# Two-layer trunk with delta-rule, retention, mLSTM branches and feed-forward

A Trainium2 kernel in Tile, and a series of changes to it. Each change is traced through the code, then its result is given.

Each of two layers projects 256 prefill and 32 sample tokens, runs a delta-rule, a retention and an mLSTM branch, mixes them through gates, and applies layer norm, a feed-forward block and a second layer norm. TensorE multiplies operands split into a high and a low part (`mm3`) into PSUM tiles of the tags `px` and `pm`; VectorE, ScalarE and GpSimd work on SBUF tiles, and large ones share the slots of tag `B`. A `Filler` spreads the matmuls of a gate or input projection over other stages, and `later` holds state updates that `tick` issues one at a time. `finish` normalises a branch output in place and returns `rest`, which transposes it and multiplies it into its gate tile. Data dependencies between tiles order the engines, and a tile's slot is given at its first write.

## The inputs

The reference program's inputs, by name, type and shape:

~~~text
x_prompt: float32 [1, 256, 1024]
x_sample: float32 [8, 4, 1024]
state_dn_conv: float32 [2, 8, 3, 1536]
state_dn_S: float32 [2, 8, 4, 128, 128]
state_ret_R: float32 [2, 8, 4, 128, 128]
state_ml_C: float32 [2, 8, 4, 128, 128]
state_ml_n: float32 [2, 8, 4, 128]
state_ml_m: float32 [2, 8, 4]
w_in: float32 [2, 1024, 9232]
dn_conv_w: float32 [2, 4, 1536]
dn_A_log: float32 [2, 4]
dn_dt_bias: float32 [2, 4]
dn_norm_w: float32 [2, 128]
ml_i_bias: float32 [2, 4]
ml_f_bias: float32 [2, 4]
ml_norm_w: float32 [2, 512]
w_br_a: float32 [2, 512, 1024]
w_br_b: float32 [2, 512, 1024]
w_br_c: float32 [2, 512, 1024]
w_out: float32 [2, 1024, 1024]
ln1_g: float32 [2, 1024]
ln1_b: float32 [2, 1024]
w_ff1: float32 [2, 1024, 4096]
w_ff2: float32 [2, 4096, 1024]
ln2_g: float32 [2, 1024]
ln2_b: float32 [2, 1024]
~~~

## The kernel

This version passes the check below. Parts that the changes do not touch are left out, as marked.

~~~python
from contextlib import nullcontext
import numpy as np
import concourse.bass as bass
import concourse.tile as tile
from concourse import mybir
from concourse._compat import with_exitstack
F32 = mybir.dt.float32
F32R = mybir.dt.float32r
BF16 = mybir.dt.bfloat16
I32 = mybir.dt.int32
AF = mybir.ActivationFunctionType
ALU = mybir.AluOpType
AX = mybir.AxisListType
PSUM = bass.MemoryType.PSUM
DRAM = bass.MemoryType.DRAM
AHEAD_IN = (0, 0, 0, 0, 1, 2, 3, 4, 5)
AHEAD_FF = (0, 0, 0, 0, 0, 0, 0, 0, 5)
GROUP = 3
FILL_C = (3, 3, 2, 3)
FILL_T = (12, 8, 8)
FILL_M = (4, 4, 4)
FILL_Q = (72, 8, 8, 2)
FILL_X = (8, 11, 10, 9, 8, 8, 10, 10, 9)
P = 128
D = 1024
T = 288
TP = 256
NB = 8
NS = 4
H = 4
L = 2
DFF = 4096
ALPHA = (2 * L) ** 0.25
LN_EPS = 1e-5
RMS_EPS = 1e-6
PAST = 2048
BIG = 1e30
SEG = {}
# ... lines 39 to 44 left out
CVW = 315
SB0 = 259
CONST = {}
_W = 0
# ... lines 49 to 54 left out
CONST_W = _W
def host_consts():
    c = np.zeros((P, CONST_W), np.float32)
    def put(n, a):
        o, s = CONST[n]
        c[:, o:o + s] = a
# ... lines 61 to 63 left out
    pos = np.concatenate([np.arange(TP), np.tile(PAST + np.arange(NS), NB)]).astype(np.float32)
# ... lines 65 to 98 left out
    for h in range(H):
        for cc in range(2):
            kd[:, cc * 4 + h] = np.exp((TP - 1 - cc * P - np.arange(P)) * lg[h]) * ks
    kd[:, 8] = np.exp((NS - 1 - tt) * lg[hh]) * ks
    put("kdec", kd)
    put("qdec", np.exp((tt + 1) * lg[hh])[:, None])
    sg = np.ones((P, 1))
    sg[32:64] = -1
# ... lines 107 to 112 left out
    put("cm16", (s // 16 == t // 16))
    put("gsel", s % 32 == np.arange(44)[None, :])
    r = np.arange(P)
    part, b2, t4 = r % 32 // 8, r % 8 // NS, r % NS
    stk = np.zeros((P, 10))
# ... lines 118 to 127 left out
    m[:, 2] = np.where(t < s, 0, BIG)
    m[:, 3] = np.where(s <= t, 0, BIG)
    m[:, 4] = np.where(le, 0, -BIG)
    m[:, 5] = np.where(same & (tt[None, :] < tt[:, None]), 0, BIG)
    m[:, 6] = np.where(le, 0, BIG)
    sel = np.zeros((P, 8), np.float32)
    for h in range(H):
        sel[h, h] = 1
        sel[32 + h, h] = 1
        sel[64 + h, 4 + h] = 1
        sel[96 + h, 4 + h] = 1
    lgam = [float(np.exp(NS * lg[h])) for h in range(H)]
    eye16 = np.tile(np.eye(16, dtype=np.float32).reshape(1, 256), (72, 1))
    return c, m.reshape(P, -1), sel, lgam, np.eye(P, dtype=np.float32), eye16
CHUNKS = ("dq", "dk", "dv", "z", "rq", "rk", "rv", "rg", "mq", "mk", "mv", "mo", "g")
CH0 = {}
_o = 0
# ... lines 145 to 147 left out
VECS = {}
_V = 0
# ... lines 150 to 153 left out
VEC_W = _V
def tiles_of(w, kt, cw):
    l, k, n = w.shape
    w = w.reshape(l, k // (kt * P), kt, P, n // cw, cw)
    return np.ascontiguousarray(w.transpose(0, 1, 4, 3, 2, 5)).reshape(l, k // (kt * P), n // cw, P, kt * cw)
def device_arrays(inp):
# ... lines 160 to 163 left out
    w = i["w_in"]
    cols = np.concatenate([np.arange(SEG[n], SEG[n] + (3072 if n == "g" else 512)) for n in CHUNKS])
    d["w_in"] = tiles_of(w[:, :, cols], 8, P)[:, 0]
    gw = np.concatenate([w[:, :, SEG[n]:SEG[n] + 4] for n in ("beta", "mf", "decay", "mi")]
# ... lines 168 to 171 left out
    d["w_out"] = tiles_of(i["w_out"], 8, P)[:, 0]
    d["w_ff1"] = tiles_of(i["w_ff1"], 8, P)[:, 0]
    d["w_ff2"] = tiles_of(i["w_ff2"], 8, P)
    d["cstate"] = np.ascontiguousarray(
# ... lines 176 to 182 left out
    def put(n, a):
        o, s = VECS[n]
        v[:, :, o:o + s] = a
# ... lines 186 to 202 left out
OUTS = (("y", (P, 8 * T)), ("o_conv", (L, P, 12 * 27)), ("p_S", (L, P, 512)), ("p_R", (L, P, 512)),
# ... lines 204 to 220 left out
def tile_trunk(ctx, tc, a):
    nc = tc.nc
    GAM4 = host_consts()[3]
    V, S, G, PE, SP = nc.vector, nc.scalar, nc.gpsimd, nc.tensor, nc.sync
    def pool(name, bufs, **k):
        return ctx.enter_context(tc.tile_pool(name=name, bufs=bufs, **k))
# ... lines 227 to 237 left out
    def nm(s):
        cnt[0] += 1
        return f"{s}_{cnt[0]}"
    def B(name, dt=F32):
        return bp.tile([P, 1260], dt, tag="B", name=nm(name))
    def u9(tl):
        return tl[:, :1152].rearrange("p (u s) -> p u s", s=P)
    def h4(tl):
        return tl[:, :1152].rearrange("p (h t) -> p h t", t=T)
    def HT(name, dt=F32):
        return hp.tile([P, 512], dt, tag="H", name=nm(name))
    def R(name, dt=F32):
        return rp.tile([P, T], dt, tag="R", name=nm(name))
    def PX(name):
        return pmx.tile([P, 512], F32, tag="px", name=nm(name))
    def PM(name):
        return pmm.tile([P, 512], F32, tag="pm", name=nm(name))
    def K(name, *shape, dt=F32, bufs=None):
        kw = {} if bufs is None else {"bufs": bufs}
        return kp.tile([P] + list(shape), dt, tag=name, name=nm(name), **kw)
    XF = xp.tile([P, 8, T], F32, tag="XF", name=nm("XF"))
    XH = xp.tile([P, 8, T + 2], F32R, tag="XH", name=nm("XH"))
    XL = xp.tile([P, 8, T + 2], F32R, tag="XL", name=nm("XL"))
    ones = cp.tile([P, P], F32, name="ones")
    V.memset(ones, 1.0 / 128.0)
    QM = [cp.tile([P, H, T], F32, name=f"QM{i}") for i in range(2)]
    for m_ in QM:
        G.memset(m_, 0.0)
    RB = cp.tile([P, T], F32R, name="RB")
    V.memset(RB.bitcast(F32), 0.0)
    vec = cp.tile([P, L, VEC_W], F32, name="vec")
    ident = cp.tile([P, P], F32, name="ident")
    cst = cp.tile([P, CONST_W], F32, name="cst")
    msk = cp.tile([P, 7, P], BF16, name="msk")
    selr = cp.tile([P, 8], F32, name="selr")
    sel = cp.tile([P, 8], F32R, name="sel")
    def C(n):
        o, s_ = CONST[n]
        return cst[:, o:o + s_]
    def VEC(l, n_, i, n=1):
        o = VECS[n_][0] + i
        return vec[:, l, o:o + n]
    def split(dst_h, dst_l, src, scale=None):
        if scale is None:
            S.copy(dst_h, src)
            V.tensor_tensor(dst_l, src, dst_h.bitcast(F32), op=ALU.subtract)
        else:
            S.activation(dst_h, src, AF.Copy, scale=scale)
            V.scalar_tensor_tensor(dst_l, src, scale, dst_h.bitcast(F32), op0=ALU.mult, op1=ALU.subtract)
    class Stream:
        def __init__(self, blocks, KT):
            self.blocks, self.KT, self.after = list(blocks), KT, None
            self.ready = []
        def get(self, where="W", parts=1):
            if not self.ready:
                KT = self.KT
                sw = 1024 // KT
                r = wp.tile([P, KT, sw], F32, tag="wr", name=nm("wr"))
                blk = self.blocks.pop(0).rearrange("p (k c) -> p k c", k=KT)
                ks = [slice(i * KT // parts, (i + 1) * KT // parts) for i in range(parts)]
                for k in ks:
                    SP.dma_start(r[:, k, :], blk[:, k, :])
                if where == "W":
                    hi = wp.tile([P, KT, sw], F32R, tag="wh", name=nm("wh"), bufs=3)
                    lo = wp.tile([P, KT, sw], F32R, tag="wl", name=nm("wl"), bufs=3)
                else:
                    hi, lo = (B(n_, F32R)[:, :1024].rearrange("p (k c) -> p k c", k=KT) for n_ in ("bh", "bl"))
                for k in ks:
                    S.copy(hi[:, k, :], r[:, k, :])
                    with nullcontext() if self.after is None else tc.issue_after(self.after):
                        V.tensor_tensor(lo[:, k, :], r[:, k, :], hi[:, k, :].bitcast(F32), op=ALU.subtract)
                self.ready = [(hi[:, :, q:q + P], lo[:, :, q:q + P]) for q in range(0, sw, P)]
            return self.ready.pop(0)
    def mm3(ps, hi, lo, xh, xl, start=True, stop=True):
        KT = len(xh)
        for k in range(KT):
            PE.matmul(ps, hi[:, k, :], xh[k], start=start and k == 0, stop=False)
            PE.matmul(ps, hi[:, k, :], xl[k], start=False, stop=False)
            PE.matmul(ps, lo[:, k, :], xh[k], start=False, stop=stop and k == KT - 1)
    def mm3_group(pss, tiles, xh, xl, ks=range(8)):
        for k in ks:
            for ps, (hi, lo) in zip(pss, tiles):
                PE.matmul(ps, hi[:, k, :], xh[k], start=k == 0, stop=False)
                PE.matmul(ps, hi[:, k, :], xl[k], start=False, stop=False)
                PE.matmul(ps, lo[:, k, :], xh[k], start=False, stop=k == 7)
    def rsqrt(out, x, shape):
# ... lines 324 to 336 left out
        V.scalar_tensor_tensor(out, u_, 1.875, y, op0=ALU.add, op1=ALU.mult)
    def bc(col, n):
        return col.unsqueeze(2).to_broadcast([col.shape[0], col.shape[1], n])
    def bcm(m, n):
        return m.unsqueeze(1).to_broadcast([P, n, m.shape[1]])
    GRP = ((0, 4), (4, 8), (8, 9))
    def transpose9(src_p, src_s, evac):
        for g, (u0, u1) in enumerate(GRP):
            ps = PX("tp")
            for u in range(u0, u1):
                src = src_p(u // 4, u % 4) if u < 8 else src_s
                PE.transpose(ps[:, (u - u0) * P:(u - u0 + 1) * P], src, ident)
            evac(u0, u1, ps[:, :(u1 - u0) * P].rearrange("p (u s) -> p u s", s=P))
# ... lines 350 to 359 left out
    def in_stream(l, seg, n):
        return Stream([a["w_in"][l, CH0[seg] + i] for i in range(n)], 8)
    def gate_weights(l):
        gw = R("gw")[:, :TP].rearrange("p (k c) -> p k c", k=8)
        SP.dma_start(gw.rearrange("p k c -> p (k c)"), a["w_gate"][l])
        return gw
    def prefetch_in(l):
        sk, sv = in_stream(l, "dk", 4), in_stream(l, "dv", 4)
        got, gw = [], []
        def at(f):
            if f == 2:
                gw.append(gate_weights(l))
            n = AHEAD_IN[f]
            while len(got) < n:
                got.append((sk if len(got) < 4 else sv).get("B"))
            return got[:GROUP], (got[GROUP:], sv, gw[0] if gw else None)
        return at
# ... lines 377 to 384 left out
    for l in range(L):
# ... lines 386 to 388 left out
        def tick(n=1):
            while later and n:
                later.pop(0)()
                n -= 1
        def proj(seg, fn, st=None, done=(), n=4):
            st = in_stream(l, seg, n) if st is None else st
            for j in range(n):
                if j < len(done):
                    fn(j, done[j])
                    continue
                hi, lo = st.get()
                ps = PM("pj")
                mm3(ps[:, :T], hi, lo, xh, xl)
                fn(j, ps[:, :T])
                tick()
        class Filler:
            def __init__(self, seg, ev):
                self.st, self.ev, self.j, self.k = in_stream(l, seg, 4), ev, 0, 0
                self.done = self.then = None
# ... lines 408 to 430 left out
        def paced(fill, ms, f):
            if not ms:
                return f()
            with tc.issue_after(pe_last[0].ins):
                ins = fill(0, ms)
            with tc.issue_after(ins.ins) if ins is not None else nullcontext():
                return f()
# ... lines 438 to 450 left out
        def silu_gate(seg, fill=False):
            ZG = h4(B("ZG"))
            def ev(j, ps):
                S.activation(ZG[:, j, :], ps, AF.Tanh, scale=0.5)
                V.scalar_tensor_tensor(ZG[:, j, :], ZG[:, j, :], 1.0, ps, op0=ALU.add, op1=ALU.mult)
            if fill:
                return ZG, Filler(seg, ev)
            proj(seg, ev)
            return ZG
        def tproj(seg, scale=None, fill=False):
            X_ = h4(B(seg))
            def ev(j, ps):
                if scale is None:
                    S.copy(X_[:, j, :], ps)
                else:
                    S.activation(X_[:, j, :], ps, AF.Copy, scale=scale)
            if fill:
                return X_, Filler(seg, ev)
            proj(seg, ev)
            return X_
        def sample_of(X_, name):
            s_ = K(name, H, 32, bufs=1)
            V.tensor_copy(s_, X_[:, :, TP:T])
            return s_.rearrange("p h t -> p (h t)")
        def rotary(X_):
            Y_ = h4(B("rot"))
            SP.dma_start(Y_[0:64], X_[64:128])
            SP.dma_start(Y_[64:128], X_[0:64])
            V.tensor_tensor(X_, X_, bcm(C("cos"), 4), op=ALU.mult)
            V.tensor_tensor(Y_, Y_, bcm(C("sin"), 4), op=ALU.mult)
            V.tensor_tensor(X_, X_, Y_, op=ALU.add)
            return X_
# ... lines 483 to 485 left out
        def conv_group(gi, seg, st=None, done=()):
            CV = B("CV")
# ... lines 488 to 492 left out
            def ev(j, ps):
                S.copy(cv[:, j, 3:SB0], ps[:, :TP])
                S.copy(cvs[:, j, :, 3:7], ps[:, TP:T].rearrange("p (b t) -> p b t", t=NS))
# ... lines 496 to 500 left out
            CO = B("CO")
# ... lines 502 to 515 left out
        GT = R("GT")
# ... lines 517 to 541 left out
        U = R("U")
        V.tensor_scalar(U, GT, C("sgn"), None, op0=ALU.mult)
        E_ = R("E")
# ... lines 545 to 560 left out
        CS = R("CS")
        V.tensor_tensor_scan(CS, C("rm"), U, 0.0, op0=ALU.mult, op1=ALU.add)
        Fr, gc = CS[32:36], CS[64:68]
        IT = R("IT")
# ... lines 565 to 576 left out
        LB = R("LB")
        def s84(ap):
            return ap[:, TP:T].rearrange("p (b t) -> p b t", t=NS)
# ... lines 580 to 615 left out
        DEC = K("DEC", 2, 32)
        V.tensor_scalar(DEC.rearrange("p i x -> p (i x)"), ps[:, :64], 128.0, None, op0=ALU.mult)
        COL = K("COL", 8, 9)
# ... lines 619 to 640 left out
        WX = K("WX", 2, H)
        S.activation(WX, ps[:, 2 * P:3 * P].rearrange("p (y x) -> p y x", x=32)[:, 1:3, 0:H], AF.Exp)
        EC = K("EC", 6, 9)
# ... lines 644 to 654 left out
        KP, KS = u9(B("KP")), u9(B("KS"))
        def ev_k(u0, u1, ps):
            S.activation(KS[:, u0:u1], ps, AF.Square)
            if u0 < 8:
                V.tensor_tensor(KP[:, u0:u1], ps, bc(egl[:, u0:u1], P), op=ALU.mult)
        transpose9(lambda c, h: co[:, h, c * P:(c + 1) * P], cs_, ev_k)
        V.tensor_reduce(ssqk[:, 1], KS, axis=AX.X, op=ALU.add)
# ... lines 662 to 670 left out
        def kt(u):
            return cs_ if u == 8 else co[:, u % 4, (u // 4) * P:(u // 4 + 1) * P]
# ... lines 673 to 675 left out
        transpose9(lambda c, h: co_v[:, h, c * P:(c + 1) * P], cs_v,
                   lambda u0, u1, ps: V.tensor_tensor(R9[:, u0:u1], ps, bc(hbr[:, u0:u1], P), op=ALU.mult))
        fill(FILL_T[2])
        co_q, cs_q = conv["dq"]
        QS = u9(B("QS"))
# ... lines 681 to 685 left out
        V.tensor_scalar(rqk[:, 0], rqk[:, 0], float(P) ** -0.5, None, op0=ALU.mult)
        def mm4(name, lhs, rhs, u0=0, u1=4):
            ps = PX(name)
            for u in range(u0, u1):
                pe_last[0] = PE.matmul(ps[:, (u - u0) * P:(u - u0 + 1) * P], lhs(u), rhs(u), start=True, stop=True)
            return ps[:, :(u1 - u0) * P].rearrange("p (u s) -> p u s", s=P)
        def rowmask(base, m, c, fresh_mask=True):
            ps = PX("rm")
            if m is not None:
                PE.matmul(ps, msk[:, 0, :], bcm(msk[:, m, :], 4), start=True, stop=False)
            for h in range(H):
                PE.matmul(ps[:, h * P:(h + 1) * P], sel[:, base + h:base + h + 1].to_broadcast([P, P]),
                          RB[:, c * P:(c + 1) * P], start=m is None and h == 0, stop=h == 3)
            return ps.rearrange("p (h t) -> p h t", t=P)
        def rowmask_s(base, m):
            ps = PX("rms")
            PE.matmul(ps[:, :P], msk[:, 0, :], msk[:, m, :], start=True, stop=False)
            for h in range(H):
                PE.matmul(ps[:, 32 * h:32 * h + 32], sel[:, base + h:base + h + 1].to_broadcast([P, P]),
                          RB[:, TP:T], start=False, stop=h == 3)
            return ps[:, :P]
        E2, E1 = u9(B("E2")), u9(B("E1"))
        egl1 = K("egl1", H)
        for c in range(2):
            ps = rowmask(0, 1, c)
            for h in range(H):
                S.activation(E2[:, 4 * c + h], ps[:, h, :], AF.Exp, bias=ngc[:, 4 * c + h:4 * c + h + 1])
            if c == 1:
                S.activation(egl1, ps[:, :, P - 1], AF.Exp)
            ps = rowmask(0, 2, c)
            for h in range(H):
                S.activation(E1[:, 4 * c + h], ps[:, h, :], AF.Exp, bias=gcol[:, 4 * c + h:4 * c + h + 1], scale=-1.0)
# ... lines 718 to 722 left out
        MM = E1
        for u0, u1 in GRP:
# ... lines 725 to 728 left out
            for u in range(u0, u1):
                V.scalar_tensor_tensor(MM[:, u], E1[:, u], br2[:, u:u + 1], ps[:, (u - u0) * P:(u - u0 + 1) * P],
                                       op0=ALU.mult, op1=ALU.mult)
        for c in range(2):
# ... lines 733 to 738 left out
        PT = E2
        md = dp.tile([P, 9, P], F32, tag=f"md{l}", name=f"md{l}")
        qd = dp.tile([8, 16, 9, 16], F32, tag=f"qd{l}", name=f"qd{l}")
        SP.dma_start(md, MM)
        MC = R("MC")[:, :256].rearrange("p (i j) -> p i j", j=16)
        XC = R("XC")[:, :256].rearrange("p (i j) -> p i j", j=16)
        SP.dma_start(XC[:72].rearrange("p i j -> p (i j)"), a["c_eye"])
        for b in range(8):
            SP.dma_start(MC[9 * b:9 * b + 9], md[16 * b:16 * b + 16, :, 16 * b:16 * b + 16].rearrange("i u j -> u i j"))
        TC = R("TC")
        for j in range(15):
            n = 15 - j
            tv = TC[:72, :n * (j + 1)].rearrange("p (i j) -> p i j", j=j + 1)
            V.tensor_tensor(tv, MC[:72, j + 1:16, j:j + 1].to_broadcast([72, n, j + 1]),
                            XC[:72, j:j + 1, 0:j + 1].to_broadcast([72, n, j + 1]), op=ALU.mult)
            V.tensor_tensor(XC[:72, j + 1:16, 0:j + 1], XC[:72, j + 1:16, 0:j + 1], tv, op=ALU.subtract)
        for b in range(8):
            SP.dma_start(qd[b].rearrange("i u j -> u i j"), XC[9 * b:9 * b + 9])
        qc = R("qc")[:, :144].rearrange("p (u j) -> p u j", j=16)
        SP.dma_start(qc, qd.rearrange("b i u j -> (b i) u j"))
        E32 = B("E32")[:, :1024].rearrange("p (u s) -> p u s", s=P)
        V.tensor_tensor(E32, MM[:, :8], bcm(C("m32"), 8), op=ALU.mult)
        E128 = MM
        V.tensor_tensor(E128[:, :8], MM[:, :8], bcm(C("m128"), 8), op=ALU.mult)
        def qmask(qs_ap, i):
            m_ = QM[i]
            V.tensor_copy(m_.rearrange("p h (b w) -> p h b w", w=36)[:, :, :, 0:NS],
                          qs_ap.rearrange("p (h b t) -> p h b t", h=H, b=NB))
            return m_
        def load_state(name, q, w=P):
            t_ = B("S")[:, :8 * w]
            SP.dma_start(t_, a[name][l, q])
            return t_.rearrange("p (i v) -> p i v", v=w)
        def cross(ps, qm, st, q, w=P):
            for i in range(8):
                b, h = 2 * q + i // 4, i % 4
                PE.matmul(ps[32 * h:32 * h + 32, :w], qm[:, h, 32 * b:32 * b + 32], st[:, i, :],
                          start=b == 0, stop=b == NB - 1, tile_position=(0, 32 * h))
        def stack(src, side, w=None):
            x = HT("sx")
            S.copy(x.rearrange("p (a r s) -> p a r s", r=4, s=8),
                   src.rearrange("p (a s) -> p a s", s=8).unsqueeze(2).to_broadcast([P, 16, 4, 8]))
            ps = PX("stk")
            for h in range(H):
                PE.transpose(ps[:, h * P:(h + 1) * P], x[:, h * P:(h + 1) * P], ident)
            hi, xb = HT("sh", F32R), HT("sb")
            c_, b_ = C("stk")[:, 2 * side:2 * side + 1], C("stk")[:, 2 * side + 1:2 * side + 2]
            if w is None:
                S.copy(hi, ps)
                S.activation(xb, ps, AF.Copy, scale=b_)
            else:
                V.tensor_tensor(xb.rearrange("p (h s) -> p h s", s=P), ps.rearrange("p (h s) -> p h s", s=P), bc(w, P),
                                op=ALU.mult)
                S.copy(hi, xb)
                S.activation(xb, xb, AF.Copy, scale=b_)
            V.scalar_tensor_tensor(hi, hi.bitcast(F32), c_, xb, op0=ALU.mult, op1=ALU.add)
            return hi
        def kexp(src):
            return stack(src, 0).rearrange("p (h k) -> p h k", h=H)
        def vexp(src, w):
            v_ = stack(src, 1, w).rearrange("p (h v) -> p h v", h=H)
            m_ = B("vx", F32R)[:, :1024].rearrange("p (h b v) -> p h b v", h=H, b=2)
            for b_ in range(2):
                S.activation(m_[:, :, b_, :], v_.bitcast(F32), AF.Copy, scale=C("stk")[:, 4 + b_:5 + b_])
            return m_
        def update(st, q, kx, vx, dec, out):
            st = st[:, :, :P]
            pre = not isinstance(dec, list)
            s4 = st.rearrange("p (b h) v -> p b h v", h=H)
            for hh in range(2):
                ps = PX("up")
                for h in (2 * hh, 2 * hh + 1):
                    o_ = ps[:, (h % 2) * TP:(h % 2) * TP + TP]
                    PE.matmul(o_, kx[32 * q:32 * q + 32, h, :], vx[32 * q:32 * q + 32, h].rearrange("p b v -> p (b v)"),
                              start=True, stop=True, tile_position=(32 * q, 0))
                pv = ps.rearrange("p (h b v) -> p b h v", b=2, v=P)
                for h in (2 * hh, 2 * hh + 1):
                    if not pre:
                        V.scalar_tensor_tensor(s4[:, :, h, :], s4[:, :, h, :], dec[h], pv[:, :, h % 2, :],
                                               op0=ALU.mult, op1=ALU.add)
                        continue
                    for b in range(2):
                        i = 8 * q + 4 * b + h
                        V.scalar_tensor_tensor(s4[:, b, h, :], s4[:, b, h, :], dec[:, i:i + 1], pv[:, b, h % 2, :],
                                               op0=ALU.mult, op1=ALU.add)
            SP.dma_start(out[l, q].rearrange("p (i v) -> p i v", v=P), st)
        OBs = [None] * 3
        def finish(OT, sig, gate, w, bi, u0, u1):
            n = u1 - u0
            O_ = OT[:, u0:u1]
            OB = OBs[bi] = gate
            ss = K(f"fss{n}", n)
            sq = u9(B("sq"))[:, :n] if n > 1 else K("sq1", 1, P)
            S.activation(sq, O_, AF.Square)
            V.tensor_reduce(ss, sq, axis=AX.X, op=ALU.add)
            if sig is not None:
                V.tensor_tensor(ss, ss, sig[:, u0:u1], op=ALU.mult)
                V.tensor_tensor(ss, ss, sig[:, u0:u1], op=ALU.mult)
            V.tensor_scalar(ss, ss, 1.0 / P, RMS_EPS, op0=ALU.mult, op1=ALU.add)
            r_ = K(f"fr{n}", n)
            rsqrt(r_, ss, [n])
            if sig is not None:
                V.tensor_tensor(r_, r_, sig[:, u0:u1], op=ALU.mult)
            V.tensor_scalar(r_, r_, 0.5, None, op0=ALU.mult)
            V.tensor_tensor(O_, O_, bc(r_, P), op=ALU.mult)
            def rest():
                for c in ((0, 1) if n > 1 else (2,)):
                    ps = PX("tp")
                    if c < 2:
                        for h in range(H):
                            PE.transpose(ps[:, h * P:(h + 1) * P], OT[:, 4 * c + h], ident)
                        sl = slice(c * P, (c + 1) * P)
                        p_ = ps.rearrange("p (h t) -> p h t", t=P)
                    else:
                        PE.transpose(ps[:, :P], OT[:, 8], ident)
                        sl = slice(TP, T)
                        p_ = ps[:, :P].rearrange("p (h t) -> p h t", t=32)
                    if w is not None:
                        V.scalar_tensor_tensor(OB[:, :, sl], p_, w, gate[:, :, sl], op0=ALU.mult, op1=ALU.mult)
                    else:
                        V.tensor_tensor(OB[:, :, sl], p_, gate[:, :, sl], op=ALU.mult)
            return rest
# ... lines 861 to 863 left out
        RK = u9(B("RK"))
        transpose9(lambda c, h: rk[:, h, c * P:(c + 1) * P], rks,
                   lambda u0, u1, ps: V.tensor_tensor(RK[:, u0:u1], ps, bc(C("kdec")[:, u0:u1], P), op=ALU.mult))
        def blocks3(kt, ks, qt, qs, evac):
            for i, (s_, t_) in enumerate(((0, 0), (1, 1), (0, 1))):
                evac(i, mm4("sc", lambda u: kt[:, u, s_ * P:(s_ + 1) * P], lambda u: qt[:, u, t_ * P:(t_ + 1) * P]))
            ps = PX("scs")
            PE.matmul(ps[:, :P], ks, qs, start=True, stop=True)
            evac(3, ps[:, :P].unsqueeze(1))
        RP = [HT("RP").rearrange("p (u s) -> p u s", s=P) for _ in range(3)] + [K("RPs", 1, P)]
        rmask = [C("rdiag"), C("rdiag"), C("roff"), C("rsam")]
        blocks3(rk, rks, rq, rqs, lambda i, ps: V.tensor_tensor(
            RP[i], ps, rmask[i].rearrange("p (u s) -> p u s", s=P), op=ALU.mult))
        RV = u9(B("RV"))
        transpose9(lambda c, h: rv[:, h, c * P:(c + 1) * P], rvs, lambda u0, u1, ps: S.copy(RV[:, u0:u1], ps))
        qm = qmask(rqs, 0)
        vx, kx = vexp(rvs, C("stk")[:, 6:10]), kexp(rks)
        OR = u9(B("OR"))
        ps = mm4("o0", lambda u: RP[0][:, u], lambda u: RV[:, u])
        S.copy(OR[:, 0:4], ps)
        ps = PX("o1")
        for h in range(H):
            PE.matmul(ps[:, h * P:(h + 1) * P], RP[2][:, h], RV[:, h], start=True, stop=False)
            PE.matmul(ps[:, h * P:(h + 1) * P], RP[1][:, h], RV[:, 4 + h], start=False, stop=True)
        S.copy(OR[:, 4:8], ps.rearrange("p (u s) -> p u s", s=P))
        gg, fill = silu_gate("rg", True)
        fin_rp = finish(OR, None, gg, None, 1, 0, 8)
        ps = PX("R2")
        for h in range(H):
            for c in range(2):
                PE.matmul(ps[:, h * P:(h + 1) * P], RK[:, 4 * c + h], RV[:, 4 * c + h], start=c == 0, stop=c == 1)
        ro = HT("ro").rearrange("p (u s) -> p u s", s=P)
        S.copy(ro, ps.rearrange("p (u s) -> p u s", s=P))
        G.dma_start(a["p_R"][l], ro.rearrange("p h v -> p (h v)"))
        fill(8)
        ps = PX("rcr")
        for q in range(4):
            st = load_state("state_ret_R", q)
            cross(ps, qm, st, q)
            later.append(lambda st=st, q=q, kx=kx, vx=vx: update(st, q, kx, vx, GAM4, a["s_R"]))
        t2 = K("smp", P, bufs=3)
        S.activation(t2, ps[:, :P], AF.Copy, scale=C("qdec"))
        ps = PX("ros")
        PE.matmul(ps[:, :P], RP[3][:, 0], RV[:, 8], start=True, stop=True)
        V.tensor_tensor(OR[:, 8], t2, ps[:, :P], op=ALU.add)
        fill(32)
        zg, fill = silu_gate("z", True)
        zfill = fill
        mq, fill.then = tproj("mq", fill=True)
        fill(0, FILL_Q[0])
        fin_rp()
        fin_r = finish(OR, None, gg, None, 1, 8, 9)
        QL = u9(B("QL"))
        V.tensor_tensor(QL.rearrange("p u (k j) -> p u k j", j=16), qc.unsqueeze(2).to_broadcast([P, 9, 8, 16]),
                        C("cm16").rearrange("p (k j) -> p k j", j=16).unsqueeze(1).to_broadcast([P, 9, 8, 16]),
                        op=ALU.mult)
        Q16 = u9(B("Q16"))
        V.transpose(Q16, QL)
        Wt = E32
        for c in range(2):
            u0, u1 = 4 * c, 4 * c + 4
            ps = mm4("W", lambda u: E32[:, u], lambda u: Q16[:, u], u0, u1)
            S.copy(Wt[:, u0:u1], ps)
            ps = paced(fill, FILL_Q[1 + c], lambda: mm4("Q32", lambda u: QL[:, u], lambda u: Wt[:, u], u0, u1))
            V.tensor_tensor(Q16[:, u0:u1], Q16[:, u0:u1], ps, op=ALU.subtract)
        NT = E32
        for c in range(2):
            u0, u1 = 4 * c, 4 * c + 4
            ps = paced(fill, 0 if c else FILL_Q[3],
                       lambda: mm4("NT", lambda u: E128[:, u], lambda u: Q16[:, u], u0, u1))
            S.copy(NT[:, u0:u1], ps)
        def solve(c, R0):
# ... lines 936 to 940 left out
            X = V0
            for it in range(3):
# ... lines 943 to 946 left out
                X = Xn
            return X
        fin_r()
        OT = u9(B("OT"))
# ... lines 951 to 957 left out
        tmp = HT("tmp").rearrange("p (u s) -> p u s", s=P)
        V.tensor_tensor(tmp, ps, bc(be[:, 4:8], P), op=ALU.mult)
        V.tensor_tensor(R9[:, 4:8], R9[:, 4:8], tmp, op=ALU.subtract)
        ps = mm4("qS", lambda u: co_q[:, u, P:TP], lambda u: S1[:, u])
# ... lines 962 to 983 left out
        MK = u9(B("MK"))
        transpose9(lambda c, h: mk[:, h, c * P:(c + 1) * P], mks,
                   lambda u0, u1, ps: V.tensor_tensor(MK[:, u0:u1], ps, bc(ekw[:, u0:u1], P), op=ALU.mult))
        MP = [HT("MP").rearrange("p (u s) -> p u s", s=P) for _ in range(3)] + [K("MPs", 1, P)]
# ... lines 988 to 995 left out
        MV = B("MV")[:, :9 * W1].rearrange("p (u s) -> p u s", s=W1)
# ... lines 997 to 999 left out
        OM = u9(B("OM"))
        dn = K("dn", 9)
        def px3(name):
            return PX(name)[:, :3 * W1].rearrange("p (u s) -> p u s", s=W1)
# ... lines 1004 to 1020 left out
        def den_(u0, u1):
            S.activation(dn[:, u0:u1], dn[:, u0:u1], AF.Abs)
            V.tensor_tensor(dn[:, u0:u1], dn[:, u0:u1], emm[:, u0:u1], op=ALU.max)
            V.reciprocal(dn[:, u0:u1], dn[:, u0:u1])
# ... lines 1025 to 1032 left out
        for q in range(4):
            st = load_state("state_dn_S", q)
            sts.append(st)
            cross(psk, km, st, q)
            cross(psq, qm, st, q)
        t1 = K("smp", W1, bufs=3)[:, :P]
        V.tensor_scalar(t1, psk[:, :P], be[:, 8:9], None, op0=ALU.mult)
        V.tensor_tensor(R9[:, 8], R9[:, 8], t1, op=ALU.subtract)
        t2 = K("smp", W1, bufs=3)[:, :P]
        S.activation(t2, psq[:, :P], AF.Copy, scale=egc[:, 8:9])
        MG = h4(B("mgate"))
        def ev_mo(j, ps):
            S.activation(MG[:, j, :], ps, AF.Tanh, scale=0.5)
            V.tensor_scalar(MG[:, j, :], MG[:, j, :], 1.0, VEC(l, "mln", j), op0=ALU.add, op1=ALU.mult)
        st_mo = in_stream(l, "mo", 4)
        def mo_tile(j):
            hi, lo = st_mo.get()
            ps = PM("pj")
            mm3(ps[:, :T], hi, lo, xh, xl)
            ev_mo(j, ps[:, :T])
        mo_tile(0)
        ps = PX("Xs")
        PE.matmul(ps[:, :P], Q16[:, 8], R9[:, 8], start=True, stop=True)
        Xs = K("smp", W1, bufs=3)[:, :P]
        S.copy(Xs, ps[:, :P])
        mo_tile(1)
# ... lines 1059 to 1062 left out
        PE.matmul(ps[:, :P], R9[:, 8], Q16[:, 8], start=True, stop=True)
        XsT = K("smp", W1, bufs=3)[:, :P]
        V.tensor_copy(XsT, ps[:, :P])
        vx = vexp(XsT, WX[:, 0])
        fin_d = finish(OT, rqk[:, 0], zg, VEC(l, "dnn", 0), 0, 8, 9)
        mo_tile(2)
        mo_tile(3)
        fin_mp = finish(OM, dn, MG, None, 2, 0, 8)
        for q in range(4):
            later.append(lambda q=q: update(sts[q], q, kx, vx, DEC[:, 0], a["s_S"]))
        qm_m = qmask(mqs, 0)
        ps = PX("mcr")
        for q in range(4):
            st = load_state("state_ml_C", q, W1)
            cross(ps, qm_m, st, q, w=W1)
            later.append(lambda st=st, q=q: update(st, q, kx_m, vx_m, DEC[:, 1], a["s_C"]))
        t2 = K("smp", W1, bufs=3)
        S.activation(t2, ps[:, :W1], AF.Copy, scale=ews[:, 8:9])
        ps = PX("mos")
        PE.matmul(ps[:, :W1], MP[3][:, 0], MV[:, 8], start=True, stop=True)
        V.tensor_tensor(OM[:, 8], t2[:, :P], ps[:, :P], op=ALU.add)
        V.tensor_tensor(dn[:, 8:9], t2[:, P:W1], ps[:, P:W1], op=ALU.add)
        den_(8, 9)
        fin_m = finish(OM, dn, MG, None, 2, 8, 9)
        G.dma_start(a["o_m"][l], mo_[32:36, :])
        MG_ = [h4(B("mg")) for _ in range(2)]
        for n_, (bi, wn) in enumerate(((1, "w_br_b"), (0, "w_br_a"), (2, "w_br_c"))):
            TG = [h4(B("tg")) for _ in range(2)]
            st = Stream([a["w_in"][l, CH0["g"] + 8 * bi + i] for i in range(8)], 8)
            for j in range(8):
                hi, lo = st.get()
                ps = PM("pg")
                mm3(ps[:, :T], hi, lo, xh, xl)
                S.activation(TG[j // 4][:, j % 4, :], ps[:, :T], AF.Tanh, scale=0.5)
                if n_ == 0:
                    tick()
                    if j in (0, 1, 4):
                        {0: fin_d, 1: fin_mp, 4: fin_m}[j]()
            OH, OL = h4(B("OH", F32R)), h4(B("OL", F32R))
            split(OH, OL, OBs[bi])
            st = Stream([a[wn][l, i] for i in range(4)], 4)
            for j in range(8):
                hi, lo = st.get()
                ps = PM("br")
                mm3(ps[:, :T], hi, lo, [OH[:, k, :] for k in range(4)], [OL[:, k, :] for k in range(4)])
                gt = TG[j // 4][:, j % 4, :]
                mg = MG_[j // 4][:, j % 4, :]
                if n_ == 0:
                    V.scalar_tensor_tensor(mg, gt, 1.0, ps[:, :T], op0=ALU.add, op1=ALU.mult)
                else:
                    V.scalar_tensor_tensor(gt, gt, 1.0, ps[:, :T], op0=ALU.add, op1=ALU.mult)
                    V.tensor_tensor(mg, mg, gt, op=ALU.add)
        MH = [h4(B("mh", F32R)) for _ in range(2)]
        ML_ = [h4(B("ml", F32R)) for _ in range(2)]
        for f in range(8):
            split(MH[f // 4][:, f % 4, :], ML_[f // 4][:, f % 4, :], MG_[f // 4][:, f % 4, :], scale=0.5)
        def layer_norm(tiles, Y4, base0, shift, gname, bname, prefetch):
            nonlocal XF, XH, XL
            last = prefetch is None
            Ys = [Y4[f // 4][:, f % 4, :] for f in range(8)]
            Cb, sd, sq_ = R("Cb"), R("sd"), R("sqs")
            nXH = nXL = None
            nxt = None if last else prefetch()
            for f, ps in enumerate(tiles):
                y = Ys[f]
                if not last:
                    nxt(f)
                if f == 0:
# ... lines 1131 to 1141 left out
                    if not last:
                        nXH = xp.tile([P, 8, T + 2], F32R, tag="XH", name=nm("XH"))
                        nXL = xp.tile([P, 8, T + 2], F32R, tag="XL", name=nm("XL"))
# ... lines 1145 to 1187 left out
            nXF = xp.tile([P, 8, T], F32, tag="XF", name=nm("XF"))
            for f in range(8):
# ... lines 1190 to 1199 left out
                else:
                    SP.dma_start(a["y"][:, f * T:(f + 1) * T], nXF[:, f, :])
            XF, XH, XL = nXF, nXH, nXL
            if last:
                return (None, None, None)
            vals = []
            for p_ in pss:
                wgb = K("wgb", 2, bufs=3)
                V.tensor_copy(wgb, p_[:, T:T + 2])
# ... lines 1209 to 1211 left out
                S.activation(u_, u_, AF.Identity, bias=wgb[:, 1:2], scale=-1.0)
                vals.append(u_)
            return vals, nxt2, ins.ins
        def out_tiles():
            mh = [MH[k // 4][:, k % 4, :] for k in range(8)]
            ml = [ML_[k // 4][:, k % 4, :] for k in range(8)]
            st = Stream([a["w_out"][l, i] for i in range(8)], 8)
            two = [st.get(), st.get()]
            pss = [PM("wo"), PM("wo")]
            mm3_group([p_[:, :T] for p_ in pss], two, mh, ml)
            for j in range(8):
                if j < 2:
                    ps = pss[j]
                else:
                    hi, lo = st.get()
                    ps = PM("wo")
                    mm3(ps[:, :T], hi, lo, mh, ml)
                yield ps[:, :T]
        def base_x(y, ps):
            V.scalar_tensor_tensor(y, XF[:, 0, :], ALPHA, ps, op0=ALU.mult, op1=ALU.add)
        def shift_x(Cb, ins):
            for f0, f1 in ((1, 3), (3, 5), (5, 8)):
                V.scalar_tensor_tensor(XF[:, f0:f1, :], XF[:, f0:f1, :], ALPHA, bcm(Cb, f1 - f0), op0=ALU.mult,
                                       op1=ALU.subtract)
            return [XF[:, f, :] for f in range(8)]
        def prefetch_ff():
            st = Stream([a["w_ff1"][l, i] for i in range(16)], 8)
            got = []
            def at(f):
                n = AHEAD_FF[f]
                while len(got) < n:
                    got.append(st.get("B"))
                return got[:GROUP], (got[GROUP:], st)
            return at
        YO = [h4(B("yo")) for _ in range(2)]
        pre, (pre2, ff_st), ff_after = layer_norm(out_tiles(), YO, base_x, shift_x, "ln1_g", "ln1_b", prefetch_ff)
        xh = [XH[:, k, :T] for k in range(8)]
        xl = [XL[:, k, :T] for k in range(8)]
        AC = [h4(B("ac")) for _ in range(2)]
        def ff_tiles():
            for half in range(2):
                FH = [h4(B("fh", F32R)) for _ in range(4)]
                FL = [h4(B("fl", F32R)) for _ in range(4)]
                def act(j, ps):
                    r_ = R("relu")
                    S.activation(r_, ps, AF.Relu)
                    V.scalar_tensor_tensor(r_, ps, 0.0, r_, op0=ALU.max, op1=ALU.mult)
                    split(FH[j // 4][:, j % 4, :], FL[j // 4][:, j % 4, :], r_)
                st = ff_st
                j0 = 0
                if half == 0:
                    tiles = pre2 + [st.get()]
                    st.after = ff_after
                    pss = [PX("f1") for _ in tiles]
                    mm3_group([p_[:, :T] for p_ in pss], tiles, xh, xl)
                    for j0, p_ in enumerate(pre + [p_[:, :T] for p_ in pss]):
                        act(j0, p_)
                    j0 += 1
                else:
                    st = Stream([a["w_ff1"][l, 16 + i] for i in range(16)], 8)
                for j in range(j0, 16):
                    if j == 8:
                        st.after = None
                    hi, lo = st.get()
                    ps = PM("f1")
                    mm3(ps[:, :T], hi, lo, xh, xl)
                    act(j, ps[:, :T])
                for f0 in range(0, 8, 2):
                    fs = (f0, f0 + 1)
                    pss = {f: PM("f2") for f in fs}
                    for kg in range(2):
                        for f in fs:
# ... lines 1284 to 1293 left out
        def base_ff(y, ps):
            V.tensor_tensor(y, y, ps, op=ALU.add)
        def shift_ff(Cb, ins):
            for i, f0, f1 in ((0, 1, 4), (1, 0, 4)):
                V.tensor_tensor(AC[i][:, f0:f1, :], AC[i][:, f0:f1, :], bcm(Cb, f1 - f0), op=ALU.subtract)
            return [AC[f // 4][:, f % 4, :] for f in range(8)]
# ... lines 1300 to 1302 left out
def kernel(**inputs):
# ... lines 1304 to 1308 left out
    for n, v in arrays.items():
        a[n[3:]] = nc.dram_tensor(n, v.shape, mybir.dt.from_np(v.dtype), kind="ExternalInput").ap()
    for n, shape in OUTS:
        a[n] = nc.dram_tensor(f"out_{n}", shape, F32, kind="ExternalOutput").ap()
# ... lines 1313 to 1317 left out
~~~

## The check

Each version is built for the chip and then run in the instruction-level simulator with its race detector on. The run must end, and the outputs must be finite and agree with the reference within bounds. A version can fail by a data race (a PSUM bank conflict among them), a semaphore race, a deadlock, NaN or inf, wrong values, a read of memory that it has not written, or a refusal by the build. The simulator fills memory that was never written with NaN and refuses most reads of bytes that still belong to an earlier tile. Tile gives a tile its slot at its first write; tiles of one tag take their slots in the order in which the code first writes them, while other ready work may be reordered; a deadlock over slots is found when the kernel is built.

## Change 1, to the kernel above

~~~diff
--- before.py
+++ after.py
@@ -910,6 +910,7 @@
         zg, fill = silu_gate("z", True)
         zfill = fill
         mq, fill.then = tproj("mq", fill=True)
+        fin_rp = finish(OR, None, gg, None, 1, 0, 8)
         fill(0, FILL_Q[0])
         fin_rp()
         fin_r = finish(OR, None, gg, None, 1, 8, 9)
@@ -1085,6 +1086,13 @@
         den_(8, 9)
         fin_m = finish(OM, dn, MG, None, 2, 8, 9)
         G.dma_start(a["o_m"][l], mo_[32:36, :])
+        ff_st, ff_got = Stream([a["w_ff1"][l, i] for i in range(16)], 8), []
+        def prefetch_ff():
+            def at(f):
+                while len(ff_got) < AHEAD_FF[f]:
+                    ff_got.append(ff_st.get("B"))
+                return ff_got[:GROUP], (ff_got[GROUP:], ff_st)
+            return at
         MG_ = [h4(B("mg")) for _ in range(2)]
         for n_, (bi, wn) in enumerate(((1, "w_br_b"), (0, "w_br_a"), (2, "w_br_c"))):
             TG = [h4(B("tg")) for _ in range(2)]
@@ -1105,6 +1113,8 @@
                 hi, lo = st.get()
                 ps = PM("br")
                 mm3(ps[:, :T], hi, lo, [OH[:, k, :] for k in range(4)], [OL[:, k, :] for k in range(4)])
+                if n_ == 2 and j in (1, 3, 5):
+                    ff_got.append(ff_st.get("B"))
                 gt = TG[j // 4][:, j % 4, :]
                 mg = MG_[j // 4][:, j % 4, :]
                 if n_ == 0:
@@ -1234,15 +1244,6 @@
                 V.scalar_tensor_tensor(XF[:, f0:f1, :], XF[:, f0:f1, :], ALPHA, bcm(Cb, f1 - f0), op0=ALU.mult,
                                        op1=ALU.subtract)
             return [XF[:, f, :] for f in range(8)]
-        def prefetch_ff():
-            st = Stream([a["w_ff1"][l, i] for i in range(16)], 8)
-            got = []
-            def at(f):
-                n = AHEAD_FF[f]
-                while len(got) < n:
-                    got.append(st.get("B"))
-                return got[:GROUP], (got[GROUP:], st)
-            return at
         YO = [h4(B("yo")) for _ in range(2)]
         pre, (pre2, ff_st), ff_after = layer_norm(out_tiles(), YO, base_x, shift_x, "ln1_g", "ln1_b", prefetch_ff)
         xh = [XH[:, k, :T] for k in range(8)]
~~~

The change calls `finish` on `OR[:, 0:8]` again before `fill(0, FILL_Q[0])`, and fetches three `w_ff1` tiles during the last branch projection through one shared `ff_st` and `ff_got`. Two things are to be checked: whether `OR[:, 0:8]` still holds the intended normalised values after both `finish` calls, and whether the early `bh` and `bl` tiles find free `B` slots without a circular wait.

The first `finish` multiplies each row of `OR[:, 0:8]` by 0.5/sqrt(m + 1e-6), m being its mean square. The second finds mean square 0.25·m/(m + 1e-6) and repeats. Together they give 0.5/sqrt(m(1 + 4e-6) + 4e-12): for m from 1e-4 up, within 0.5 percent of one call. Both calls pass the same `gg`, and only the second `rest` is called, so the gate is applied once. The second `sq` is written just before `zg`, which finds a slot in the kernel above, and `V.tensor_reduce` frees `sq` without a further `B` write.

At j = 5, two `MG_`, two `TG`, `OH`, `OL` and six fetched tiles make 12 `B` tiles. The split of `MG_` needs 2 + 4 + 6, `out_tiles` with `YO` needs 4 + 6 + 2, and f = 8 needs 10 + 2 once `MH` and `ML_` are read.

The pool has at least 12 slots: when `mcr` is first written, four `sts`, the first `state_ml_C` tile, `vx`, `gg`, `zg`, `MG`, `OT`, `OM` and `MV` all have readers behind it in `px` or `B` order. The matmuls that free `bh` and `bl` need no further `B` tile, so no circle closes.

Verdict: it passes the check.

Result: the version passed the check.

## Change 2, on top of change 1

~~~diff
--- before.py
+++ after.py
@@ -895,6 +895,7 @@
         ro = HT("ro").rearrange("p (u s) -> p u s", s=P)
         S.copy(ro, ps.rearrange("p (u s) -> p u s", s=P))
         G.dma_start(a["p_R"][l], ro.rearrange("p h v -> p (h v)"))
+        gg, fill = silu_gate("rg", True)
         fill(8)
         ps = PX("rcr")
         for q in range(4):
@@ -910,7 +911,6 @@
         zg, fill = silu_gate("z", True)
         zfill = fill
         mq, fill.then = tproj("mq", fill=True)
-        fin_rp = finish(OR, None, gg, None, 1, 0, 8)
         fill(0, FILL_Q[0])
         fin_rp()
         fin_r = finish(OR, None, gg, None, 1, 8, 9)
~~~

The change adds a second `silu_gate("rg", True)` before `fill(8)` and removes the second `finish` call on `OR[:, 0:8]`. Two things are to be checked: whether the gate tile that `fin_rp` reads is one that a `Filler` has written, and whether `OBs[1]` finally names a tile holding both the columns that `fin_rp` writes and those that `fin_r` writes.

Every call of `silu_gate("rg", True)` makes its own `ZG` and its own `Filler`, whose `ev` writes only that `ZG`. The first `gg` goes into `finish(OR, None, gg, None, 1, 0, 8)`, and its `rest` keeps that tile as both `gate` and `OB`. The added line then rebinds `gg` and `fill`. `fill(8)` and `fill(32)` therefore write the second tile, and the first filler is never called.

`fin_rp()` reaches `V.tensor_tensor(OB[:, :, sl], p_, gate[:, :, sl], op=ALU.mult)` with the first tile on both sides. That instruction is the tile's first write, so the slot is given there, and the same instruction reads the slot. The bytes it reads still belong to an earlier `B` tile, and the read is refused.

A second fault follows. `fin_r` sets `OBs[1]` to the second tile, whose columns 0 to 255 were never multiplied by the normalised `OR`. The branch loop splits that tile much later, so the refused read comes first; on a chip this would still give wrong values.

Verdict: it reads memory that it has not written, or goes out of bounds.

Result: the version read memory that it had not written, or went out of bounds.

~~~text
RuntimeError: Attempt to read data for sbuf tensor ZG_223_1505 (id: 173) accessed memory that's potentially conflicting with
  - RV_207_1443 (line 242, id: 164)
~~~

## Change 3, to the kernel above

~~~diff
--- before.py
+++ after.py
@@ -756,10 +756,6 @@
             SP.dma_start(qd[b].rearrange("i u j -> u i j"), XC[9 * b:9 * b + 9])
         qc = R("qc")[:, :144].rearrange("p (u j) -> p u j", j=16)
         SP.dma_start(qc, qd.rearrange("b i u j -> (b i) u j"))
-        E32 = B("E32")[:, :1024].rearrange("p (u s) -> p u s", s=P)
-        V.tensor_tensor(E32, MM[:, :8], bcm(C("m32"), 8), op=ALU.mult)
-        E128 = MM
-        V.tensor_tensor(E128[:, :8], MM[:, :8], bcm(C("m128"), 8), op=ALU.mult)
         def qmask(qs_ap, i):
             m_ = QM[i]
             V.tensor_copy(m_.rearrange("p h (b w) -> p h b w", w=36)[:, :, :, 0:NS],
@@ -804,6 +800,8 @@
         def update(st, q, kx, vx, dec, out):
             st = st[:, :, :P]
             pre = not isinstance(dec, list)
+            if pre:
+                G.tensor_tensor(st, st, bc(dec[:, 8 * q:8 * q + 8], P), op=ALU.mult)
             s4 = st.rearrange("p (b h) v -> p b h v", h=H)
             for hh in range(2):
                 ps = PX("up")
@@ -816,11 +814,9 @@
                     if not pre:
                         V.scalar_tensor_tensor(s4[:, :, h, :], s4[:, :, h, :], dec[h], pv[:, :, h % 2, :],
                                                op0=ALU.mult, op1=ALU.add)
-                        continue
-                    for b in range(2):
-                        i = 8 * q + 4 * b + h
-                        V.scalar_tensor_tensor(s4[:, b, h, :], s4[:, b, h, :], dec[:, i:i + 1], pv[:, b, h % 2, :],
-                                               op0=ALU.mult, op1=ALU.add)
+                if pre:
+                    hs = s4[:, :, 2 * hh:2 * hh + 2, :]
+                    V.tensor_tensor(hs, hs, pv, op=ALU.add)
             SP.dma_start(out[l, q].rearrange("p (i v) -> p i v", v=P), st)
         OBs = [None] * 3
         def finish(OT, sig, gate, w, bi, u0, u1):
@@ -886,8 +882,6 @@
             PE.matmul(ps[:, h * P:(h + 1) * P], RP[2][:, h], RV[:, h], start=True, stop=False)
             PE.matmul(ps[:, h * P:(h + 1) * P], RP[1][:, h], RV[:, 4 + h], start=False, stop=True)
         S.copy(OR[:, 4:8], ps.rearrange("p (u s) -> p u s", s=P))
-        gg, fill = silu_gate("rg", True)
-        fin_rp = finish(OR, None, gg, None, 1, 0, 8)
         ps = PX("R2")
         for h in range(H):
             for c in range(2):
@@ -895,6 +889,7 @@
         ro = HT("ro").rearrange("p (u s) -> p u s", s=P)
         S.copy(ro, ps.rearrange("p (u s) -> p u s", s=P))
         G.dma_start(a["p_R"][l], ro.rearrange("p h v -> p (h v)"))
+        gg, fill = silu_gate("rg", True)
         fill(8)
         ps = PX("rcr")
         for q in range(4):
@@ -910,6 +905,7 @@
         zg, fill = silu_gate("z", True)
         zfill = fill
         mq, fill.then = tproj("mq", fill=True)
+        fin_rp = finish(OR, None, gg, None, 1, 0, 8)
         fill(0, FILL_Q[0])
         fin_rp()
         fin_r = finish(OR, None, gg, None, 1, 8, 9)
@@ -919,6 +915,10 @@
                         op=ALU.mult)
         Q16 = u9(B("Q16"))
         V.transpose(Q16, QL)
+        E32 = B("E32")[:, :1024].rearrange("p (u s) -> p u s", s=P)
+        V.tensor_tensor(E32, MM[:, :8], bcm(C("m32"), 8), op=ALU.mult)
+        E128 = MM
+        V.tensor_tensor(E128[:, :8], MM[:, :8], bcm(C("m128"), 8), op=ALU.mult)
         Wt = E32
         for c in range(2):
             u0, u1 = 4 * c, 4 * c + 4
~~~

The change moves the `E32` and `E128` masks, the `rg` gate and the first `finish` later, and makes `update` scale `st` on GpSimd before one add per half. Two things are to be checked: whether the broadcast `dec` slice and `pv` match the block order of `st`, and whether the new first-write order of `E32`, `sq` and their neighbours lets every `B` slot be freed.

`load_state` lays a state tile out as eight blocks i = 4·b + h. `dec[:, 8 * q:8 * q + 8]` has the same order, since the removed code indexed `8 * q + 4 * b + h`, and `bc` spreads each entry over 128 columns. `pv` views `ps` as b, h, v; `hs` takes heads 2·hh and 2·hh + 1 of both b. Every block is scaled once and added to once. The Trainium skill, page "PSUM — Partial Sum Buffer", bars GpSimd from PSUM; the scale touches only SBUF. The data dependency through `st` puts the scale before the add.

`E32` used to be first written ahead of `RK` and held through the `NT` matmuls. It is now first written after `Q16`, so it occupies a part of its old interval; `MM[:, :8]` is not written between. `sq` of the moved `finish` is written where the kernel above still held `E32`, so that slot is spare. Its only reader, `V.tensor_reduce`, frees it without any `B` write. The single `gg` is filled by `fill(8)` and `fill(32)` before `fin_rp()`. No slot waits in a circle.

Verdict: it passes the check.

Result: the version passed the check.

## Change 4, on top of change 1

~~~diff
--- before.py
+++ after.py
@@ -910,7 +910,6 @@
         zg, fill = silu_gate("z", True)
         zfill = fill
         mq, fill.then = tproj("mq", fill=True)
-        fin_rp = finish(OR, None, gg, None, 1, 0, 8)
         fill(0, FILL_Q[0])
         fin_rp()
         fin_r = finish(OR, None, gg, None, 1, 8, 9)
~~~

The change removes the second `finish` call on `OR[:, 0:8]`, leaving the earlier one, and keeps the early `w_ff1` fetches. Two things are to be checked: whether the `bh` and `bl` tiles fetched during the last branch projection can hold their `B` slots until `layer_norm` uses them, and whether `fin_rp` still pairs the normalised `OR[:, 0:8]` with the gate that `fill` writes.

The early fetches write six `bh` and `bl` tiles between `OL` and the first `mh` tile. At j = 5 they stand beside two `MG_`, two `TG`, `OH` and `OL`: 12. During the final split, two `MG_`, four `MH` and `ML_` and the six make 12; with `YO` in `out_tiles`, 4 + 6 + 2 is 12. At f = 8 two more pairs replace `MH` and `ML_`: 10 + 2.

The pool is at least that large. When `mcr` is first written, four `sts`, one `state_ml_C` tile, `vx`, `gg`, `zg`, `MG`, `OT`, `OM` and `MV` all await readers that lie later in `px` or `B` order. The matmuls that release the fetched tiles write PSUM tiles, so they need no new `B` slot. `ff_got` delivers blocks 0 to 4, and `ff_st` goes on with 5.

One `finish` call on `OR[:, 0:8]` remains, after both `S.copy` writes into those eight blocks. It keeps `gg`, the tile that this same `silu_gate` call's `fill` writes at `fill(8)` and `fill(32)`. `fill` is next rebound at `zg, fill`, and `fin_rp()` comes later, so gate and rows match.

Verdict: it passes the check.

Result: the version passed the check.

## Change 5, on top of change 3

~~~diff
--- before.py
+++ after.py
@@ -797,27 +797,35 @@
             for b_ in range(2):
                 S.activation(m_[:, :, b_, :], v_.bitcast(F32), AF.Copy, scale=C("stk")[:, 4 + b_:5 + b_])
             return m_
-        def update(st, q, kx, vx, dec, out):
-            st = st[:, :, :P]
+        def update(sts_, kx, vx, dec, out):
             pre = not isinstance(dec, list)
-            if pre:
-                G.tensor_tensor(st, st, bc(dec[:, 8 * q:8 * q + 8], P), op=ALU.mult)
-            s4 = st.rearrange("p (b h) v -> p b h v", h=H)
-            for hh in range(2):
-                ps = PX("up")
+            sts_ = [t_[:, :, :P] for t_ in sts_]
+            s4s = [t_.rearrange("p (b h) v -> p b h v", h=H) for t_ in sts_]
+            def half(hh):
+                pss = [PX("up") for _ in range(4)]
+                if pre:
+                    for q in range(4):
+                        for b in range(2):
+                            for h in (2 * hh, 2 * hh + 1):
+                                i = 8 * q + 4 * b + h
+                                S.activation(s4s[q][:, b, h, :], s4s[q][:, b, h, :], AF.Copy, scale=dec[:, i:i + 1])
                 for h in (2 * hh, 2 * hh + 1):
-                    o_ = ps[:, (h % 2) * TP:(h % 2) * TP + TP]
-                    PE.matmul(o_, kx[32 * q:32 * q + 32, h, :], vx[32 * q:32 * q + 32, h].rearrange("p b v -> p (b v)"),
-                              start=True, stop=True, tile_position=(32 * q, 0))
-                pv = ps.rearrange("p (h b v) -> p b h v", b=2, v=P)
-                for h in (2 * hh, 2 * hh + 1):
-                    if not pre:
-                        V.scalar_tensor_tensor(s4[:, :, h, :], s4[:, :, h, :], dec[h], pv[:, :, h % 2, :],
-                                               op0=ALU.mult, op1=ALU.add)
-                if pre:
-                    hs = s4[:, :, 2 * hh:2 * hh + 2, :]
-                    V.tensor_tensor(hs, hs, pv, op=ALU.add)
-            SP.dma_start(out[l, q].rearrange("p (i v) -> p i v", v=P), st)
+                    for q in range(4):
+                        PE.matmul(pss[q][:, (h % 2) * TP:(h % 2) * TP + TP], kx[32 * q:32 * q + 32, h, :],
+                                  vx[32 * q:32 * q + 32, h].rearrange("p b v -> p (b v)"),
+                                  start=True, stop=True, tile_position=(32 * q, 0))
+                for q in range(4):
+                    pv = pss[q].rearrange("p (h b v) -> p b h v", b=2, v=P)
+                    if pre:
+                        s_ = s4s[q][:, :, 2 * hh:2 * hh + 2, :]
+                        V.tensor_tensor(s_, s_, pv, op=ALU.add)
+                    else:
+                        for h in (2 * hh, 2 * hh + 1):
+                            V.scalar_tensor_tensor(s4s[q][:, :, h, :], s4s[q][:, :, h, :], dec[h], pv[:, :, h % 2, :],
+                                                   op0=ALU.mult, op1=ALU.add)
+                    if hh:
+                        SP.dma_start(out[l, q].rearrange("p (i v) -> p i v", v=P), sts_[q])
+            return [lambda: half(0), lambda: half(1)]
         OBs = [None] * 3
         def finish(OT, sig, gate, w, bi, u0, u1):
             n = u1 - u0
@@ -892,10 +900,11 @@
         gg, fill = silu_gate("rg", True)
         fill(8)
         ps = PX("rcr")
+        rts = []
         for q in range(4):
-            st = load_state("state_ret_R", q)
-            cross(ps, qm, st, q)
-            later.append(lambda st=st, q=q, kx=kx, vx=vx: update(st, q, kx, vx, GAM4, a["s_R"]))
+            rts.append(load_state("state_ret_R", q))
+            cross(ps, qm, rts[q], q)
+        later += update(rts, kx, vx, GAM4, a["s_R"])
         t2 = K("smp", P, bufs=3)
         S.activation(t2, ps[:, :P], AF.Copy, scale=C("qdec"))
         ps = PX("ros")
@@ -1068,14 +1077,14 @@
         mo_tile(2)
         mo_tile(3)
         fin_mp = finish(OM, dn, MG, None, 2, 0, 8)
-        for q in range(4):
-            later.append(lambda q=q: update(sts[q], q, kx, vx, DEC[:, 0], a["s_S"]))
+        later += update(sts, kx, vx, DEC[:, 0], a["s_S"])
         qm_m = qmask(mqs, 0)
         ps = PX("mcr")
+        cts = []
         for q in range(4):
-            st = load_state("state_ml_C", q, W1)
-            cross(ps, qm_m, st, q, w=W1)
-            later.append(lambda st=st, q=q: update(st, q, kx_m, vx_m, DEC[:, 1], a["s_C"]))
+            cts.append(load_state("state_ml_C", q, W1))
+            cross(ps, qm_m, cts[q], q, w=W1)
+        later += update(cts, kx_m, vx_m, DEC[:, 1], a["s_C"])
         t2 = K("smp", W1, bufs=3)
         S.activation(t2, ps[:, :W1], AF.Copy, scale=ews[:, 8:9])
         ps = PX("mos")
~~~

The change makes `update` handle four state tiles in two deferred halves, using four `PX` tiles at once and scaling on ScalarE in place of GpSimd. Two things are to be checked: whether four `up` tiles can hold `px` slots together wherever `tick` runs a half, and whether the `B` slots of `rts`, `sts` and `cts` are released before later `B` writes depend on them.

`PX("up")` reserves nothing; a slot is given at the first matmul into each tile. Tile `pss[q]` receives two matmuls, for heads 2·hh and 2·hh + 1, and is read only by the VectorE work for that q. None of these instructions needs another `up` tile. If fewer than four slots are free, `pss[0]` can be completed, read and released while `pss[3]` waits, because ready work may pass a waiting first write. Each head of a tile has its own 256 columns. The ScalarE copies use `i = 8 * q + 4 * b + h`, sixteen per half, so every block is scaled once before its add.

`rts`, `sts` and `cts` are last read by the DMA in `half(1)`, and neither half writes a new `B` tile. Each group is released after two ticks, where the version it starts from needed four. In the gate loop `TG[0]` is written before the first tick and `TG[1]` at j = 4, after four ticks, which cover two complete groups. The four deferred halves of `sts` and `cts` fit into the loop's eight ticks, so every state tile is released before `OH`. Under `proj`, `tproj` and `silu_gate` first write their tile at j = 0, before any of its ticks, so they first write no `B` tile between two halves.

Verdict: it passes the check.

Result: the version passed the check.

## Change 6, to the kernel above

~~~diff
--- before.py
+++ after.py
@@ -756,10 +756,6 @@
             SP.dma_start(qd[b].rearrange("i u j -> u i j"), XC[9 * b:9 * b + 9])
         qc = R("qc")[:, :144].rearrange("p (u j) -> p u j", j=16)
         SP.dma_start(qc, qd.rearrange("b i u j -> (b i) u j"))
-        E32 = B("E32")[:, :1024].rearrange("p (u s) -> p u s", s=P)
-        V.tensor_tensor(E32, MM[:, :8], bcm(C("m32"), 8), op=ALU.mult)
-        E128 = MM
-        V.tensor_tensor(E128[:, :8], MM[:, :8], bcm(C("m128"), 8), op=ALU.mult)
         def qmask(qs_ap, i):
             m_ = QM[i]
             V.tensor_copy(m_.rearrange("p h (b w) -> p h b w", w=36)[:, :, :, 0:NS],
@@ -895,6 +891,7 @@
         ro = HT("ro").rearrange("p (u s) -> p u s", s=P)
         S.copy(ro, ps.rearrange("p (u s) -> p u s", s=P))
         G.dma_start(a["p_R"][l], ro.rearrange("p h v -> p (h v)"))
+        gg, fill = silu_gate("rg", True)
         fill(8)
         ps = PX("rcr")
         for q in range(4):
@@ -910,6 +907,7 @@
         zg, fill = silu_gate("z", True)
         zfill = fill
         mq, fill.then = tproj("mq", fill=True)
+        fin_rp = finish(OR, None, gg, None, 1, 0, 8)
         fill(0, FILL_Q[0])
         fin_rp()
         fin_r = finish(OR, None, gg, None, 1, 8, 9)
@@ -919,6 +917,10 @@
                         op=ALU.mult)
         Q16 = u9(B("Q16"))
         V.transpose(Q16, QL)
+        E32 = B("E32")[:, :1024].rearrange("p (u s) -> p u s", s=P)
+        V.tensor_tensor(E32, MM[:, :8], bcm(C("m32"), 8), op=ALU.mult)
+        E128 = MM
+        V.tensor_tensor(E128[:, :8], MM[:, :8], bcm(C("m128"), 8), op=ALU.mult)
         Wt = E32
         for c in range(2):
             u0, u1 = 4 * c, 4 * c + 4
~~~

The change moves the `E32` and `E128` masks later and adds a second `rg` `silu_gate` and a second `finish` on `OR[:, 0:8]`, keeping the first of each. Two things are to be checked: whether `OR[:, 0:8]` holds the intended normalised values after both `finish` calls, and whether every gate tile read through `fin_rp`, `fin_r` and `OBs[1]` is the one that `fill` writes.

The first `finish` scales each row of `OR[:, 0:8]` by 0.5/sqrt(m + 1e-6), m being its mean square; the second repeats this on rows of mean square 0.25·m/(m + 1e-6). The product is 0.5/sqrt(m(1 + 4e-6) + 4e-12), one normalisation with a smaller epsilon, within 0.5 percent for m from 1e-4 up. `OR[:, 8]` lies outside both calls and is normalised once, for `fin_r`.

The added `silu_gate` rebinds `gg` and `fill` before `fill(8)`, so `fill(8)` and `fill(32)` write the second gate from a fresh `in_stream`. The second `finish` then rebinds `fin_rp` and sets `OBs[1]` to that same tile, and `fin_r` receives it too. Columns 0 to 255 and 256 to 287 are thus gated in one tile. The first gate is held by the discarded `rest` and the discarded `Filler`: it is neither written nor read, so it takes no slot.

`E32` is now written after `Q16` and held for a part of its old time. The second `sq` is written before `E32` takes its slot, where the kernel above already held it, and `V.tensor_reduce` frees it.

Verdict: it passes the check.

Result: the version passed the check.
